# A change to a kernel

A Trainium2 kernel in raw Bass. Each change is traced through the code before it is run; then its result is given, and at the end why.

## The inputs

From the reference program:

~~~python
D_MODEL = 1024
BATCH = 1
SEQ = 1024
DEPTH = 1
N_META = 16
HGRN_HEAD_V = 128
HGRN_WIDTH = D_MODEL // 2
HGRN_HEADS = HGRN_WIDTH // HGRN_HEAD_V
HGRN_EXPAND = 128
HGRN_KDIM = HGRN_HEADS * HGRN_EXPAND
CHUNK = 64
POOL_WINDOWS = (2, 4, 8, 16)
POOL_GROUPS = len(POOL_WINDOWS)
POOL_WIDTH = D_MODEL // 2
POOL_GROUP_DIM = POOL_WIDTH // POOL_GROUPS
D_FF = 2816
CONV_WIDTH = 3
EPS = 1e-6
LOG_FLOOR = 1e-30
SPLITS = (HGRN_KDIM, HGRN_KDIM, HGRN_WIDTH, HGRN_WIDTH, POOL_WIDTH, D_MODEL, D_MODEL)
IN_COLS = sum(SPLITS)
ATT_HEADS = 8
ATT_KV_HEADS = 2
ATT_HEAD_DIM = 64
ATT_GROUP = ATT_HEADS // ATT_KV_HEADS
WINDOW = 128
BLOCK = 128
ML_HEADS = 4
ML_HEAD_DIM = 128
ML_CHUNK = 64
CONV_WIDTH_2 = 4
MEM_LEN = 256
X_HEADS = 4
X_HEAD_DIM = 128
N_GROUPS = 4
EXPERTS_PER_GROUP = 8
N_EXPERTS = N_GROUPS * EXPERTS_PER_GROUP
TOP_K = 2
D_EXPERT = 512
MOE_BLOCK = 128
ATT_Q = ATT_HEADS * ATT_HEAD_DIM
ATT_KV = ATT_KV_HEADS * ATT_HEAD_DIM
ML_W = ML_HEADS * ML_HEAD_DIM
def setup_inputs(seed=0):
    out = dict(first_inputs(seed))
    for name, value in second_inputs(seed + 1).items():
        if name != "x":
            out[name + "_2"] = value
    return out
def setup_inputs(seed=0):
    import zlib
    import numpy as np
    out = dict(_drawn_inputs(seed))
    spreads = {}
    factors = {'ffn_conv_b': 3.187,
     'conv_b_2': 7.349,
     'att_sinks_2': 3.051,
     'norm_att_out_2': 5.505,
     'norm_ml_out_2': 5.01,
     'norm_cross_2': 8.0,
     'norm_mem_2': 8.0,
     'norm_ffn_2': 4.099,
     'b_router_group_2': 5.819,
     'b_router_expert_2': 6.589,
     'norm_final_2': 2.815}
    for name, (base, spread) in spreads.items():
        noise = np.random.default_rng([zlib.crc32(name.encode()), seed]).standard_normal(out[name].shape)
        drawn = base * np.exp(spread * noise) if base else spread * noise
        out[name] = __import__('jax').numpy.asarray(drawn.astype(out[name].dtype))
    for name, factor in factors.items():
        out[name] = (out[name] * factor).astype(out[name].dtype)
    return out
~~~

## The kernel

This version passes the check below. Parts that the changes do not touch are left out, as marked.

~~~python
from contextlib import ExitStack
import concourse.bass as bass
from concourse import mybir
F32 = mybir.dt.float32
F32R = mybir.dt.float32r
I32 = mybir.dt.int32
U32 = mybir.dt.uint32
ALU = mybir.AluOpType
ACT = mybir.ActivationFunctionType
AX = mybir.AxisListType
ds = bass.ds
P = 128
D = 1024
KD = D // P
SEQ = 1024
META = 16
HEAD = P - META
WIDE = SEQ + P
CHUNKS = WIDE // P
# ... lines 20 to 27 left out
BANK = 512
# ... lines 29 to 39 left out
QH, DH = 8, 64
WIN = 128
NB = SEQ // P
# ... lines 43 to 45 left out
NE, NG, EPG = 32, 4, 8
# ... lines 47 to 50 left out
ROUTER = NG + NE
# ... lines 52 to 57 left out
def buffer(ctx, nc, name, shape, dt=F32, side="left"):
    return ctx.enter_context(nc.sbuf_tensor(name, shape, dt, side=side))
# ... lines 60 to 66 left out
    at, out = 0, {}
    for name, _, n in VECS:
# ... lines 69 to 75 left out
def product(pe, out, w, x, c, n, made=None):
    (wh, wl), (xh, xl) = w, x
    tiles = wh.shape[1]
    for t in range(tiles):
        if made is not None:
            pe.wait_ge(made, t + 1)
        pe.matmul(out, wh[:, t, :], xh[t][:, c:c + n], start=t == 0, stop=False)
# ... lines 83 to 88 stand in the diff
    def __init__(self, ctx, nc, name, used, raw, hi, lo):
        self.loaded0, self.loaded1, self.hi_made, self.lo_made = sems(ctx, nc, name, "w_in0 w_in1 w_hi w_lo")
        self.raw, self.hi, self.lo = raw, hi, lo
# ... lines 92 to 95 left out
    def high(self, act, n, s, round_):
# ... lines 97 to 99 left out
        act.copy(self.hi[:, s, :, :], self.raw[:, s, :, :]).then_inc(self.hi_made, 1)
# ... lines 101 to 105 left out
def inverse_root(act, sums, out, eps, log_made, made, n=1, at=0, width=D):
# ... lines 107 to 122 left out
def stage_load(nc, ctx, A, K, bank, h0, u, h0_dram, v_d, raw, w_in, early):
# ... lines 124 to 130 left out
    ident, ones, vec, level, causal, sums_d = (K[n] for n in ("ident", "ones", "vec", "level", "causal", "reset"))
# ... lines 132 to 134 left out
    BLOCKS = NB + 1
    with ExitStack() as inner:
# ... lines 137 to 142 left out
        ss = buffer(inner, nc, "l_ss", [P, 3, BLOCKS])
# ... lines 144 to 164 left out
        def _(sp):
# ... lines 166 to 182 left out
            sp.dma_start(gain[:, :], A["mix_norm_pre"].to_broadcast([P, D])).then_inc(gain_in, 16)
# ... lines 184 to 189 left out
            for name, source, n in VECS:
                a = A[source]
                c = VEC[name]
                if name == "norm_att":
                    for e in range(2):
                        sp.dma_start(rows[c % P:c % P + n, c // P, e * DH:(e + 1) * DH],
                                     a[:, e * n * DH:(e + 1) * n * DH].rearrange("o (j d) -> (o j) d", d=DH)).then_inc(rows_in, 16)
# ... lines 197 to 222 left out
        def _(pool):
            pool.memset(ident[:, :], 0.0).then_inc(ident_zero, 1)
            pool.wait_ge(ident_zero, 1)
            pool.affine_select(ident[:, :], ident[:, :], [[-1, P]], ALU.not_equal, 1.0, base=0, channel_multiplier=1).then_inc(ident_made, 1)
            pool.memset(rows[:, :, :], 0.0).then_inc(rows_zero, 1)
            pool.memset(ones[:, :], 1.0).then_inc(made, 1)
# ... lines 229 to 383 left out
def stage_hgrn_in(nc, ctx, A, K, bank, u, q_d, k_d, lf_d, raw, wh, wl, w_in, early):
# ... lines 385 to 391 left out
    with ExitStack() as inner:
# ... lines 393 to 469 left out
        def _(dve):
            count = 0
            def then(ins):
                nonlocal count
                count += 1
                ins.then_inc(chain, 1)
                dve.wait_ge(chain, count)
# ... lines 477 to 492 left out
            for i, (kind, t) in enumerate(INPUTS):
# ... lines 494 to 498 left out
                lt = ls[:, t % 2, HEAD:]
# ... lines 500 to 523 left out
def stage_recur(nc, ctx, A, K, bank, u, q_d, k_d, lf_d, v_d, o, sig_d, pool_d, raw, wh, wl, pool_rows, proj):
# ... lines 525 to 530 left out
    ident, level, reset = K["ident"], K["level"], K["reset"]
# ... lines 532 to 538 left out
    with ExitStack() as inner:
# ... lines 540 to 566 left out
        def _(sp):
# ... lines 568 to 575 left out
            def chunk(c):
                if c >= 2:
                    sp.wait_ge(o_mm, c - 1)
                sp.dma_start(kc[:, c % 2, :], k_d[c].rearrange("p h t -> p (h t)")).then_inc(qk_in[c % 2], 16)
                sp.dma_start(qc[:, c % 2, :], q_d[c].rearrange("p h t -> p (h t)")).then_inc(qk_in[c % 2], 16)
                sp.dma_start(vc[:, c % 2, :], v_d[c]).then_inc(v_in[c % 2], 16)
# ... lines 582 to 617 left out
        def _(pe):
            def dense(e):
                if e >= PARTS:
                    return
                n, to, c, size = part(e)
# ... lines 623 to 672 left out
            def then(ins):
                nonlocal chained
                chained += 1
                ins.then_inc(pool_chain, 1)
                dve.wait_ge(pool_chain, chained)
# ... lines 678 to 776 left out
        def _(act):
# ... lines 778 to 790 left out
            def keep(e):
                if e < 0 or e >= PARTS:
                    return
                n, to, _, size = part(e)
# ... lines 795 to 837 left out
def stage_branches(nc, ctx, A, K, bank, o, sig_d, pool_d, op, pz, z, zh, pooled, proj):
# ... lines 839 to 843 left out
    ones, vec, eps = K["ones"], K["vec"], K["eps"]
# ... lines 845 to 852 left out
    with ExitStack() as inner:
# ... lines 854 to 912 left out
        def _(act):
# ... lines 914 to 924 left out
            def root(q):
# ... lines 926 to 1108 left out
def stage_ffn(nc, ctx, A, K, bank, y, acc, h, h_store, u, inner_, raw, w_in, wh, wl, down_raw, down_in):
# ... lines 1110 to 1114 left out
    vec, ones, eps = K["vec"], K["ones"], K["eps"]
# ... lines 1116 to 1118 left out
    after = [vec[:, VEC["ffn_pre"] + k:VEC["ffn_pre"] + k + 1] for k in range(KD)]
# ... lines 1120 to 1280 left out
def stage_down(nc, ctx, A, K, bank, hidden, y, acc, h, h_load, raw, w_in, wh, wl):
# ... lines 1282 to 1285 left out
    with ExitStack() as inner:
# ... lines 1287 to 1359 left out
        def _(act):
            def high(half, k, s, n_in, made=False):
# ... lines 1362 to 1366 left out
                act.copy(xh[:, s, :], part).then_inc(hi_made, 1)
# ... lines 1368 to 1406 left out
def stage_in2(nc, ctx, A, K, bank, y, h, h_store, u, qa, ka, va, qk, vm, og, cols, dist, sinks, rows_d):
    (gin0, gin1, w0, w1, misc, g_hi, g_lo, g_used, gmm, sig_made, g_kept, hi_made, lo_made, mm, taken, conv, conv_used, cleared,
     gates_made, rturned, act_rows, rows, aturned, cols_made, rows_out, made, logs, rstd_made, scaled, h_made, sq_made, sq_used, u_hi, u_lo, logs2,
     rstd2, turned2, rcol_made, stored) = sems(
        ctx, nc, "i", "gin0 gin1 w0 w1 misc g_hi g_lo g_used gmm sig_made g_kept hi_made lo_made mm taken conv conv_used cleared "
        "gates_made rturned act_rows rows aturned cols_made rows_out made logs rstd_made scaled h_made sq_made sq_used u_hi u_lo logs2 "
        "rstd2 turned2 rcol_made stored")
    g_in, w_in = (gin0, gin1), (w0, w1)
    ident, vec, reset, ones, eps = K["ident"], K["vec"], K["reset"], K["ones"], K["eps"]
# ... lines 1416 to 1423 left out
    with ExitStack() as inner:
        raw = buffer(inner, nc, "i_raw", [P, KD * WIDTHS2[0]])
        wh = buffer(inner, nc, "i_w_hi", [P, KD * WIDTHS2[0]], F32R)
# ... lines 1427 to 1432 stand in the diff
        v_rows, q_rows = vm[0:ML_H, 0:4 * SEQ], qa[0:ML_H, :, :].rearrange("p k t -> p (k t)")
        gi, lf, m_, negm = (v_rows[:, j * SEQ:(j + 1) * SEQ] for j in range(4))
        b, a = (q_rows[:, j * SEQ:(j + 1) * SEQ] for j in range(2))
        row2 = q_rows[:, 2 * SEQ:4 * SEQ].rearrange("p (c r t) -> p c r t", r=2, t=P)
        v_heads = vm[:, :].rearrange("p (c h t) -> p c h t", c=NB, h=ML_H)
        rstd, token = va[:, 1:, :].rearrange("p c t -> p (c t)"), ka[:, P:P + SEQ]
# ... lines 1439 to 1448 left out
        def _(sp):
            def load_group(n):
                for h in range(2):
                    half, at = slice(4 * h, 4 * h + 4), 0
                    for c, size in GROUPS2[n]:
                        sp.dma_start(group(raw, n)[:, half, at:at + size], w[:, half, c:c + size]).then_inc(g_in[h], 16)
# ... lines 1455 to 1461 stand in the diff
            sp.wait_ge(g_lo, KD)
            for n in range(TILES2):
                if n >= 2:
                    sp.wait_ge(lo_made, n - 1)
                to = slot(raw, n)
                if n < QTILE:
                    sp.dma_start(to, w[:, :, 768 + n * P:768 + (n + 1) * P]).then_inc(w_in[n % 2], 16)
                elif n < KTILE:
                    for e in range(2):
                        c = (n - QTILE + 4 * e) * DH
                        sp.dma_start(to[:, :, e * DH:(e + 1) * DH], w[:, :, c:c + DH]).then_inc(w_in[n % 2], 16)
                else:
                    sp.dma_start(to, w[:, :, 4 * P:5 * P]).then_inc(w_in[n % 2], 16)
# ... lines 1475 to 1565 left out
        def _(act):
            def high_group(n, k):
# ... lines 1568 to 1575 left out
                act.copy(group(wh, n)[:, k, :], group(raw, n)[:, k, :]).then_inc(g_hi, 1)
            def high(n):
# ... lines 1578 to 1582 left out
                act.copy(slot(wh, n), slot(raw, n)).then_inc(hi_made, 1)
# ... lines 1584 to 1607 left out
            for j in range(2):
                act.activation(lf[:, j * BANK:(j + 1) * BANK], bank[6 + j][0:ML_H, :], ACT.Abs).then_inc(act_rows, 1)
            for n in range(QTILE):
                high(n + 2)
                if n == 0:
                    act.wait_ge(act_rows, 2)
                    act.activation(lf, lf, ACT.Exp, scale=-1.0).then_inc(act_rows, 1)
                    act.wait_ge(act_rows, 3)
                    act.activation(lf, lf, ACT.Ln, bias=1.0).then_inc(act_rows, 1)
# ... lines 1617 to 1629 left out
        def _(dve):
            chained = 0
            def then(ins):
                nonlocal chained
                chained += 1
                ins.then_inc(rows, 1)
                dve.wait_ge(rows, chained)
# ... lines 1637 to 1665 left out
            def convolve(n):
# ... lines 1667 to 1671 left out
                dve.tensor_scalar(t0, g[:, 0:SEQ], taps[:, 0, n:n + 1], vec[:, cb + n:cb + n + 1], ALU.mult, ALU.add).then_inc(conv, 1)
# ... lines 1673 to 1676 left out
            def rows_first():
# ... lines 1678 to 1680 left out
                dve.wait_ge(act_rows, 4)
# ... lines 1682 to 1697 left out
            dve.memset(ka[:, 0:P], 0.0)
# ... lines 1699 to 1713 left out
            dve.wait_ge(turned2, 1)
            dve.tensor_copy(rcol[:, :], wide_bank(0)[:, BANK - NB:BANK]).then_inc(rcol_made, 1)
# ... lines 1716 to 1721 stand in the diff
            low(1)
            for n in range(QTILE):
# ... lines 1724 to 1748 left out
def stage_mixers(nc, ctx, A, K, bank, qa, ka, va, qk, vm, og, cols, dist, sinks, rows_d, mk, mv, mem_rows, w_in):
    (scored, logit, maxed, exped, root, turned, pt_kept, pvmm, small, spread, inverse_kept, scaled, sq_made, sums, logs, rstd_made, placed, v_wide) = sems(
# ... lines 1751 to 1760 left out
    ident, ones, vec, eps, causal = (K[n] for n in ("ident", "ones", "vec", "eps", "causal"))
    KEYS = 2 * WIN
    SC = P ** -0.5
    S, T = bank[0:2], bank[2:4]
# ... lines 1765 to 1767 left out
    with ExitStack() as inner:
        lg = buffer(inner, nc, "logits", [P, 2, QH, KEYS])
        pt = buffer(inner, nc, "probs_t", [P, 2, QH, P])
        mx = buffer(inner, nc, "row_max", [P, 2, 3, QH])
        den = buffer(inner, nc, "row_den", [P, 2, 2, QH])
        vz = buffer(inner, nc, "values_wide", [P, CHUNKS, 2, P])
# ... lines 1774 to 1793 left out
        def head(h):
            return slice(h * P, (h + 1) * P)
        def wide(h):
            return slice(h * VW, h * VW + P + 1)
# ... lines 1798 to 1800 left out
            return U[:, h * VW:h * VW + P + 1] if h < ML_H - 1 else N[:, 2 * VW:2 * VW + P + 1]
        def with_sum(c, h):
# ... lines 1803 to 1808 stand in the diff
                if c == 2:
                    sp.dma_start(mem_rows[:, :, :], A["mem_2"][0].rearrange("(b p) d -> p b d", p=P)).then_inc(mem_in, 16)
# ... lines 1811 to 1821 left out
                sp.dma_start(bc[:, c % 2, :, :], rows_d[c:c + 1, :, :, :].rearrange("a r h t -> a r (h t)").to_broadcast([P, 2, BANK])).then_inc(bc_in[c % 2], 16)
        @block.gpsimd
        def _(pool):
            ones_column = vm[:, :].rearrange("p (c h t) -> p c h t", c=NB, h=ML_H)[:, :, :, P:P + 1]
            pool.memset(ones_column, 1.0).then_inc(v_ones, 1)
            pool.memset(vz[:, :, :, :], 0.0).then_inc(v_wide, 1)
            pool.wait_ge(v_wide, 1)
            for kv in range(2):
                half = slice(kv * DH, (kv + 1) * DH)
                pool.tensor_copy(vz[:, :, kv, half], va[:, :, half]).then_inc(v_wide, 1)
# ... lines 1832 to 1847 stand in the diff
                for h in range(ML_H):
                    m = pe.matmul(M[:, head(h)], qk[:, 4 + h, chunk(c)], qk[:, h, chunk(c)], start=True, stop=True)
                m.then_inc(fmm, 1)
            def keys(c):
                if c:
                    pe.wait_ge(pt_kept, 4 * c)
                for h in range(ML_H):
                    m = pe.transpose(T[0][:, head(h)], qk[:, 4 + h, chunk(c)], ident[:, :])
# ... lines 1856 to 1897 left out
            def turn(n):
                for g in range(4):
# ... lines 1900 to 1909 left out
                    for r in range(4):
                        m = pe.transpose(T[1 - g % 2][:, r * P:(r + 1) * P], lg[:, n % 2, 2 * g + r // 2, (r % 2) * P:(r % 2 + 1) * P], ident[:, :])
                    m.then_inc(turned, 1)
            def weigh(n):
                if n == 0:
                    pe.wait_ge(v_wide, 3)
# ... lines 1916 to 1930 stand in the diff
                pe.wait_ge(sq_made, n + 1)
                pe.wait_ge(kv_kept, n + 1)
                for j in range(4):
                    m = pe.matmul(F[:, MEM:MEM + P], ones[:, :], att_sq[:, head(j)], start=j == 0, stop=j == 3)
                m.then_inc(sums, 1)
            def h_back(c):
# ... lines 1937 to 1939 left out
                else:
                    pe.wait_ge(pt_kept, 4 * NB)
# ... lines 1942 to 1950 stand in the diff
                if i < LAST:
                    scores(i + 1, (0, 1))
# ... lines 1953 to 1959 left out
                if i < LAST:
                    scores(i + 1, (2, 3))
# ... lines 1962 to 1977 left out
            att_sums(LAST)
        @block.vector
# ... lines 1980 to 1992 stand in the diff
                dve.wait_ge(logit, 4 * n + 2 * f + 2)
                dve.tensor_reduce(mx[:, s, 0, part], lg[:, s, part, :], AX.X, ALU.max).then_inc(maxed, 1)
                dve.wait_ge(maxed, made + 1)
                dve.tensor_tensor(mx[:, s, 0, part], mx[:, s, 0, part], sinks[:, part], ALU.max).then_inc(maxed, 1)
                dve.wait_ge(maxed, made + 2)
                dve.tensor_scalar(mx[:, s, 1, part], mx[:, s, 0, part], -1.0, None, ALU.mult)
                dve.tensor_tensor(mx[:, s, 2, part], sinks[:, part], mx[:, s, 0, part], ALU.subtract).then_inc(maxed, 1)
            def front(c):
# ... lines 2001 to 2005 left out
                dve.tensor_tensor(r0, r0, causal[:, :].unsqueeze(1).to_broadcast([P, ML_H, P]), ALU.add).then_inc(rm_made, 1)
            def queries(c):
# ... lines 2008 to 2010 left out
                dve.scalar_tensor_tensor(heads(qw[:, :]), qk[:, 0:4, chunk(c)], SC, heads(bc[:, c % 2, 1, :]), ALU.mult, ALU.mult).then_inc(q_made, 1)
# ... lines 2012 to 2054 left out
            def keep(n):
                for g in range(4):
# ... lines 2057 to 2059 left out
                    dve.tensor_copy(pt[:, :, 2 * g:2 * g + 2, :].rearrange("p r h t -> p h r t"), T[1 - g % 2][:, :].rearrange("p (h r t) -> p h r t", h=2, r=2)).then_inc(pt_kept, 1)
            def finish(n):
                s = n % 2
                dve.wait_ge(exped, 8 * n + 8)
                dve.wait_ge(root, n + 1)
                dve.tensor_tensor(den[:, s, 0, :], den[:, s, 0, :], mx[:, s, 2, :], ALU.add).then_inc(small, 1)
                dve.wait_ge(small, 2 * n + 1)
                dve.reciprocal(den[:, s, 1, :], den[:, s, 0, :]).then_inc(small, 1)
                dve.wait_ge(small, 2 * n + 2)
            def scale(n):
                dve.wait_ge(pvmm, n + 1)
                dve.wait_ge(inverse_kept, n + 1)
                if n >= 2:
                    dve.wait_ge(placed, n - 1)
                dve.tensor_tensor(att[:, n % 2, :], inverse_row[:, :], T[1][:, :], ALU.mult).then_inc(scaled, 1)
            def place(n):
                dve.wait_ge(rstd_made, n + 1)
                dve.tensor_tensor(qa[:, :, chunk(n)], heads(att[:, n % 2, :]), att_r[:, :].unsqueeze(1).to_broadcast([P, 4, P]), ALU.mult).then_inc(placed, 1)
# ... lines 2078 to 2116 left out
        def _(act):
# ... lines 2118 to 2126 left out
            def exponentials(n, f):
                s = n % 2
                act.wait_ge(maxed, 6 * n + 3 * f + 3)
                for h in range(4 * f, 4 * f + 4):
                    act.activation(lg[:, s, h, :], lg[:, s, h, :], ACT.Exp, bias=mx[:, s, 1, h:h + 1], accum_out=den[:, s, 0, h:h + 1]).then_inc(exped, 1)
                if f:
                    act.activation(mx[:, s, 2, :], mx[:, s, 2, :], ACT.Exp).then_inc(root, 1)
            def keep_inverse(n):
# ... lines 2135 to 2137 left out
                act.copy(inverse_row[:, :], S[0][:, :]).then_inc(inverse_kept, 1)
# ... lines 2139 to 2141 left out
            def att_root(n):
# ... lines 2143 to 2145 left out
                act.activation(att_r[:, :], F[:, MEM:MEM + P], ACT.Ln, bias=eps[:, 0:1], scale=1.0 / (QH * DH)).then_inc(logs, 1)
# ... lines 2147 to 2206 left out
XH = 4
OUT2_LOADS = 48
def load_out2(sp, A, raw, w_in, n):
    source = A["w_out_2"][0][:, n * P:(n + 1) * P]
    to = raw.rearrange("p (k n) -> p k n", k=KD)
    for e in range(2):
        half = source[e * 4 * DH:(e + 1) * 4 * DH, :].rearrange("(j d) n -> d j n", d=DH)
        sp.dma_start(to[e * DH:(e + 1) * DH, 0:4, :], half).then_inc(w_in, 16)
    sp.dma_start(to[:, 4:KD, :], source[8 * DH:, :].rearrange("(k p) n -> p k n", p=P)).then_inc(w_in, 16)
def stage_out2(nc, ctx, A, K, bank, qa, h, h_load, uh, ul, acc, raw, wh, wl, w_in):
# ... lines 2217 to 2221 left out
    after = [vec[:, VEC["norm_cross"] + k:VEC["norm_cross"] + k + 1] for k in range(KD)]
# ... lines 2223 to 2231 left out
    with ExitStack() as inner:
# ... lines 2233 to 2236 left out
        def _(sp):
# ... lines 2238 to 2247 left out
            sp.dma_start(h[:, 4:KD, BANK:SEQ], h_load[:, 4:KD, BANK:SEQ]).then_inc(hb_high, 16)
# ... lines 2249 to 2251 left out
            sp.dma_start(h[:, 0:4, BANK:SEQ], h_load[:, 0:4, BANK:SEQ]).then_inc(hb_low, 16)
# ... lines 2253 to 2255 left out
                sp.wait_ge(w_lo, TILES + n - 1)
                sp.dma_start(raw[:, n, :].rearrange("p (k n) -> p k n", k=KD), wq[:, :, n * P:(n + 1) * P]).then_inc(w_in[n], 16)
# ... lines 2258 to 2263 stand in the diff
                else:
                    pe.wait_ge(w_lo, n + 1)
# ... lines 2266 to 2305 left out
        def _(act):
            def x_high(n):
# ... lines 2308 to 2314 left out
                else:
                    act.copy(xh[:, k, :], x(n)).then_inc(x_hi, 1)
            def high(n):
# ... lines 2318 to 2320 left out
                act.copy(wh[:, n % 2, :], raw[:, n % 2, :]).then_inc(w_hi, 1)
# ... lines 2322 to 2358 left out
def stage_cross(nc, ctx, A, K, bank, h, uh, ul, acc, mk, mv, raw, first_hi, first_lo, w_in, wr, br, router_gain):
# ... lines 2360 to 2363 left out
    ident, ones, eps, vec = K["ident"], K["ones"], K["eps"], K["vec"]
# ... lines 2365 to 2369 left out
    with ExitStack() as inner:
# ... lines 2371 to 2375 left out
        pt = buffer(inner, nc, "x_probs_t", [P, 2 * XH, P])
        mx = buffer(inner, nc, "x_max", [P, 2, XH])
        den = buffer(inner, nc, "x_den", [P, 2, 2, XH])
# ... lines 2379 to 2387 left out
        def _(sp):
# ... lines 2389 to 2396 left out
            sp.dma_start(wr[:, :, 0:NG], A["w_router_group_2"][0].rearrange("(k p) n -> p k n", p=P)).then_inc(router_in, 16)
            sp.dma_start(wr[:, :, NG:ROUTER], A["w_router_expert_2"][0].rearrange("(k p) n -> p k n", p=P)).then_inc(router_in, 16)
            sp.dma_start(br[:, 0:NG], A["b_router_group_2"].to_broadcast([P, NG])).then_inc(router_in, 16)
            sp.dma_start(br[:, NG:ROUTER], A["b_router_expert_2"].to_broadcast([P, NE])).then_inc(router_in, 16)
            sp.dma_start(router_gain[:, :], A["norm_ffn_2"].to_broadcast([P, D])).then_inc(router_in, 16)
# ... lines 2402 to 2407 left out
        def _(pe):
# ... lines 2409 to 2416 left out
            def scores(n):
                pe.wait_ge(q_kept, 4 if n < 4 else 8)
                if n >= 2:
                    pe.wait_ge(exped, 4 * n - 4)
                for j in range(XH):
                    m = pe.matmul(bank[n % 2 * 2 + j // 2][:, (j % 2) * MEM:(j % 2 + 1) * MEM], q[:, j, n * P:(n + 1) * P], mk[:, j, :], start=True, stop=True)
                m.then_inc(scored, 1)
            def turn(n):
                pe.wait_ge(probs, n + 1)
# ... lines 2426 to 2457 left out
            for c in range(NB):
                m = pe.matmul(bank[3][:, c:c + 1], acc[:, c * P:(c + 1) * P], ones[:, 0:1], start=True, stop=True)
            m.then_inc(summed, 1)
            query(0, 2)
            query(0, 3)
            scores(0)
# ... lines 2464 to 2469 stand in the diff
                attend(n)
                scores(n + 2)
            turn(3)
            attend(3)
            scores(5)
            project(0, 0)
            for n in range(4, 7):
# ... lines 2477 to 2479 left out
                if n < 6:
                    scores(n + 2)
# ... lines 2482 to 2490 left out
        def _(dve):
            def maxima(n):
                s = n % 2
                dve.wait_ge(scored, n + 1)
# ... lines 2495 to 2499 left out
            def normalize(n):
                s = n % 2
                dve.wait_ge(exped, 4 * n + 4)
                dve.reciprocal(den[:, s, 1, :], den[:, s, 0, :]).then_inc(inverted, 1)
                dve.wait_ge(inverted, n + 1)
                dve.tensor_tensor(pr[:, s, :, :], pr[:, s, :, :], den[:, s, 1, :].unsqueeze(2).to_broadcast([P, XH, MEM]), ALU.mult).then_inc(probs, 1)
            def keep_turned(n):
                if n:
                    dve.wait_ge(omm, n)
                for g in range(2):
                    dve.wait_ge(turned, 2 * n + g + 1)
                    dve.tensor_copy(pt[:, 4 * g:4 * g + 4, :], bank[4 + g][:, :].rearrange("p (h t) -> p h t", h=4)).then_inc(pt_kept, 1)
# ... lines 2512 to 2547 left out
        def _(act):
            def high(n):
# ... lines 2550 to 2552 left out
                act.copy(wh[n % 4], raw[:, n % 2, :]).then_inc(hi_made, 1)
            def keep_query(e, t):
                act.wait_ge(qmm, 4 * e + t + 1)
                act.copy(q[:, t, e * BANK:(e + 1) * BANK], bank[4 + t if e == 0 else 7][:, :]).then_inc(q_kept, 1)
            def exponentials(n):
# ... lines 2558 to 2561 left out
                for j in range(XH):
                    act.activation(pr[:, s, j, :], bank[2 * s + j // 2][:, (j % 2) * MEM:(j % 2 + 1) * MEM], ACT.Exp, scale=rstd[:, 2, n:n + 1],
                                   bias=mx[:, s, j:j + 1], accum_out=den[:, s, 0, j:j + 1]).then_inc(exped, 1)
            def attended_high(n):
                act.wait_ge(omm, n + 1)
                act.copy(attended(uh, n), bank[6][:, :].rearrange("p (h t) -> p h t", h=XH)).then_inc(co_hi, 1)
# ... lines 2568 to 2600 left out
def stage_route(nc, ctx, A, K, bank, h, gates, assigned, token, table, xn_d, wr, br, gain, raw, pieces_in):
    (turned, x_kept, x_half, lmm, squared, roots, xn_made, stored_a, stored_b, stored_c, stored_d, rmm, cnt, iotas, rows, act_rows, marked, weighed, listed, lt_kept, l_turned) = sems(
        ctx, nc, "r", "turned x_kept x_half lmm squared roots xn_made stored_a stored_b stored_c stored_d rmm cnt iotas rows act_rows marked weighed listed lt_kept l_turned")
    ident, ones, eps, lower = (K[n] for n in ("ident", "ones", "eps", "lower"))
# ... lines 2605 to 2615 stand in the diff
        tt = buffer(inner, nc, "r_tmp", [P, NB, NE])
        oh1 = buffer(inner, nc, "r_first", [P, NB, NE])
        oh2 = buffer(inner, nc, "r_second", [P, NB, NE])
        both = buffer(inner, nc, "r_both", [P, NB + 1, NE])
        before = buffer(inner, nc, "r_before", [P, NB, NE])
# ... lines 2621 to 2649 left out
        def _(pool):
            pool.iota(iota[:, :], [[1, P]], base=0, channel_multiplier=0, allow_small_or_imprecise_dtypes=True).then_inc(iotas, 1)
            pool.iota(begins[:, :], [[P, MAXB]], base=0, channel_multiplier=0, allow_small_or_imprecise_dtypes=True).then_inc(iotas, 1)
            pool.iota(own[:, :], [[P, 2 * NB]], base=-2 * SEQ, channel_multiplier=1, allow_small_or_imprecise_dtypes=True).then_inc(iotas, 1)
            pool.iota(spare[:, :], [[1, 1]], base=2 * SEQ, channel_multiplier=1, allow_small_or_imprecise_dtypes=True).then_inc(iotas, 1)
# ... lines 2655 to 2661 stand in the diff
                logits(0, k)
            for b in range(NB):
                block_of = rows_of(h, b)
# ... lines 2665 to 2668 left out
                for k in range(KD):
                    m = pe.transpose(bank[2 * (b % 2) + k // 4][:, (k % 4) * P:(k % 4 + 1) * P], block_of[:, k, :], ident[:, :])
                m.then_inc(turned, 1)
                if b < NB // 2:
# ... lines 2673 to 2683 stand in the diff
                if c == NB:
                    pe.wait_ge(weighed, 1)
                m = pe.matmul(bank[7][:, 0:MAXB], at_place[:, c, :], in_block[:, c, :], start=c == 0, stop=c == 2 * NB - 1)
            m.then_inc(listed, 1)
        @block.scalar
        def _(act):
            act.preload_act_table_set(LN_EXP)
            for b in range(NB):
# ... lines 2692 to 2698 stand in the diff
                x.then_inc(x_kept, 1)
                act.wait_ge(x_kept, b + 1)
# ... lines 2701 to 2704 left out
                act.activation(sq[:, :].rearrange("p (k t) -> p k t", t=P), rows_of(h, b), ACT.Square, accum_out=ss[:, 0, b:b + 1]).then_inc(squared, 1)
                if b % 2:
                    act.wait_ge(squared, b + 1)
                    act.activation(ss[:, 1, b - 1:b + 1], ss[:, 0, b - 1:b + 1], ACT.Ln, bias=eps[:, 0:1], scale=1.0 / D).then_inc(roots, 1)
                    act.wait_ge(roots, b)
                    act.activation(ss[:, 2, b - 1:b + 1], ss[:, 1, b - 1:b + 1], ACT.Exp, scale=-0.5).then_inc(roots, 1)
            act.wait_ge(act_rows, 1)
            act.activation(g4b[:, :, :], g4b[:, :, :], ACT.Exp).then_inc(act_rows, 1)
            act.wait_ge(act_rows, 3)
            act.activation(sm[:, 6, :], sm[:, 6, :], ACT.Exp).then_inc(act_rows, 1)
        @block.vector
        def _(dve):
            n = 0
            def then(ins):
                nonlocal n
                n += 1
                ins.then_inc(rows, 1)
                dve.wait_ge(rows, n)
            def over(ap, m):
                return ap.unsqueeze(2).to_broadcast([P, NB, m])
# ... lines 2725 to 2729 left out
            def normed(b):
# ... lines 2731 to 2736 left out
                dve.scalar_tensor_tensor(xn[:, b % 4, :].rearrange("p (k j q) -> p j q k", k=KD, j=KD), rows_of(h, b).rearrange("p j (q k) -> p j q k", k=KD),
                                         ss[:, 2, b:b + 1], gain[:, :].rearrange("p (j q k) -> p j q k", j=KD, k=KD), ALU.mult, ALU.mult).then_inc(xn_made, 1)
# ... lines 2739 to 2751 left out
            keep_half(7)
            normed(4)
            normed(5)
            dve.wait_ge(roots, NB)
            dve.wait_ge(l_turned, NB)
            then(dve.tensor_tensor(lg[:, :, :], bank[4][:, 0:NB * ROUTER].rearrange("p (b n) -> p b n", n=ROUTER), over(ss[:, 2, :], ROUTER), ALU.mult))
            then(dve.tensor_tensor(lg[:, :, :], lg[:, :, :], along(br[:, :], ROUTER), ALU.add))
            then(dve.tensor_reduce(sm[:, 0, :], lg[:, :, 0:NG], AX.X, ALU.max))
            dve.tensor_tensor(g4b[:, :, :], lg[:, :, 0:NG], over(sm[:, 0, :], NG), ALU.subtract).then_inc(act_rows, 1)
            then(dve.tensor_tensor(g4[:, :, :], lg[:, :, 0:NG], over(sm[:, 0, :], NG), ALU.is_equal))
            then(dve.scalar_tensor_tensor(g4[:, :, :], g4[:, :, :], -BIG, along(iota[:, 0:NG], NG), ALU.mult, ALU.add))
            then(dve.tensor_reduce(sm[:, 1, :], g4[:, :, :], AX.X, ALU.min))
            then(dve.tensor_scalar(sm[:, 1, :], sm[:, 1, :], BIG, None, ALU.add))
            then(dve.tensor_tensor(g4[:, :, :], over(sm[:, 1, :], NG), along(iota[:, 0:NG], NG), ALU.is_equal))
            then(dve.tensor_scalar(g4[:, :, :], g4[:, :, :], -NEG, NEG, ALU.mult, ALU.add))
            then(dve.tensor_tensor(em[:, :, :].rearrange("p b (g e) -> p b g e", g=NG), lg[:, :, NG:ROUTER].rearrange("p b (g e) -> p b g e", g=NG),
                                   g4[:, :, :].unsqueeze(3).to_broadcast([P, NB, NG, EPG]), ALU.add))
            for j, (src, oh) in enumerate(((em, oh1), (em2, oh2))):
                then(dve.tensor_reduce(sm[:, 2 + j, :], src[:, :, :], AX.X, ALU.max))
                then(dve.tensor_tensor(tt[:, :, :], src[:, :, :], over(sm[:, 2 + j, :], NE), ALU.is_equal))
# ... lines 2772 to 2774 left out
                then(dve.tensor_tensor(oh[:, :, :], over(sm[:, 4, :], NE), along(iota[:, 0:NE], NE), ALU.is_equal))
                if j == 0:
                    then(dve.scalar_tensor_tensor(em2[:, :, :], oh[:, :, :], 2 * NEG, em[:, :, :], ALU.mult, ALU.add))
            dve.wait_ge(act_rows, 2)
            dve.tensor_tensor(sm[:, 6, :], sm[:, 3, :], sm[:, 2, :], ALU.subtract).then_inc(act_rows, 1)
            then(dve.tensor_reduce(sm[:, 5, :], g4b[:, :, :], AX.X, ALU.add))
            dve.wait_ge(act_rows, 4)
# ... lines 2782 to 2844 left out
def stage_experts(nc, ctx, A, K, bank, assigned, token, table, xn_d, y_d, raw, pieces_in, h, gates, out):
# ... lines 2846 to 2852 left out
    ident, eps = K["ident"], K["eps"]
    with ExitStack() as inner:
# ... lines 2855 to 2866 left out
        ss = buffer(inner, nc, "y_ss", [P, 3, NB])
        from_ = buffer(inner, nc, "k_from", [P, 2], I32)
        to = buffer(inner, nc, "k_to", [P, 2], I32)
# ... lines 2870 to 2879 left out
        def _(sp):
# ... lines 2881 to 2886 left out
            sp.dma_start(gain[:, :], A["norm_final_2"].rearrange("(a d) -> a d", a=1).to_broadcast([P, D])).then_inc(gain_in, 16)
# ... lines 2888 to 2902 left out
            for b in range(NB):
                if b >= RAW:
                    sp.wait_ge(mixed, b - RAW + 1)
                for j in range(2):
                    sp.dma_start(raw[:, b % RAW, j * D:(j + 1) * D], y_d[j * SEQ + b * P:j * SEQ + (b + 1) * P, :]).then_inc(loaded[b % RAW], 16)
# ... lines 2908 to 2957 left out
        def _(pe):
# ... lines 2959 to 2983 left out
            def hidden_rows(b):
                pe.wait_ge(hb_made, b + 1)
                pe.wait_ge(h_lo, b)
                for k in range(KE):
                    m = pe.transpose(bank[4][:, k * P:(k + 1) * P], hb[:, k * P:(k + 1) * P], ident[:, :])
                m.then_inc(hturned, 1)
            def body(b, n_in, s, q0):
# ... lines 2991 to 2999 left out
                pe.wait_ge(y_kept_a, b - 1)
                pe.wait_ge(y_kept_b, b - 1)
# ... lines 3002 to 3008 stand in the diff
            rows(1, 1)
            pe.wait_ge(hb_made, 1)
            for k in range(KE):
                m = pe.transpose(bank[4][:, k * P:(k + 1) * P], hb[:, k * P:(k + 1) * P], ident[:, :])
# ... lines 3013 to 3032 left out
        def _(act):
            loops = act.value_load(table[0:1, PAIRS:PAIRS + 1], min_val=NE // 2 - 1, max_val=MAXB // 2 - 1)
            def high(turn, r, q, fresh=False):
# ... lines 3036 to 3039 left out
                act.copy(wh[:, q, :], raw[:, r, :]).then_inc(hi_made, 1)
            def rows_high(b):
                act.wait_ge(turned, b + 1)
                for h in range(2):
                    act.copy(xh[:, KE * h:KE * h + KE, :], tiles(bank[h][:, :])).then_inc(x_hi, 1)
            def hidden_high(b):
                act.wait_ge(hturned, b + 1)
                act.copy(hh[:, :, :], tiles(bank[4][:, :])).then_inc(h_hi, 1)
# ... lines 3048 to 3050 left out
            def keep(b, s, n_done):
                act.wait_ge(used, n_done)
                act.wait_ge(y_stored, b + 1)
                act.copy(y[:, s, 0:BANK], bank[5][:, :]).then_inc(y_kept_a, 1)
# ... lines 3055 to 3082 left out
            for b in range(NB):
# ... lines 3084 to 3086 left out
                act.activation(wide(sq[:, :]), rows_of(h, b), ACT.Square, accum_out=ss[:, 0, b:b + 1]).then_inc(squared, 1)
                act.wait_ge(squared, 3 * b + 1)
                act.activation(ss[:, 1, b:b + 1], ss[:, 0, b:b + 1], ACT.Ln, bias=eps[:, 0:1], scale=1.0 / D).then_inc(squared, 1)
                act.wait_ge(squared, 3 * b + 2)
                act.activation(ss[:, 2, b:b + 1], ss[:, 1, b:b + 1], ACT.Exp, scale=-0.5).then_inc(squared, 1)
# ... lines 3092 to 3159 left out
def program(nc, A, out):
# ... lines 3161 to 3170 left out
    with ExitStack() as ctx:
        K = constants(ctx, nc)
        buffer(ctx, nc, "edge", [P, 2 * LINE - 8], side="right")
        bank = [ctx.enter_context(nc.psum_tensor(f"bank{j}", [P, BANK], F32)) for j in range(8)]
        before = nc.snapshot_sems()
# ... lines 3176 to 3201 left out
        with ExitStack() as ffn:
# ... lines 3203 to 3224 left out
            qa = buffer(att, nc, "qa", [P, 4, SEQ], side="right")
            vm = buffer(mixers, nc, "vm", [P, NB * ML_H * VW], side="right")
            ka = buffer(mixers, nc, "ka", [P, WIDE], side="right")
# ... lines 3228 to 3232 left out
        with mixers:
# ... lines 3234 to 3236 left out
            sinks = buffer(mixers, nc, "sinks", [P, QH], side="right")
# ... lines 3238 to 3246 left out
        with memory:
# ... lines 3248 to 3252 left out
            wr = buffer(router, nc, "r_w", [P, KD, ROUTER], side="right")
# ... lines 3254 to 3283 left out
~~~

## The check

Each version is built for the chip and then run in the instruction-level simulator with its race detector on. The run must end, and the outputs must be finite and agree with the reference within bounds. A version can fail by a data race, a semaphore race, a deadlock, NaN or inf, wrong values, a read of memory that it has not written, or a refusal by the build. The simulator fills memory that was never written with NaN and refuses most reads of bytes that still belong to an earlier tile.

## Change 1, to the kernel above

~~~diff
--- before.py
+++ after.py
@@ -83,6 +83,9 @@
         pe.matmul(out, wh[:, t, :], xl[t][:, c:c + n], start=False, stop=False)
         m = pe.matmul(out, wl[:, t, :], xh[t][:, c:c + n], start=False, stop=t == tiles - 1)
     return m
+def constant_products(pe, K, out, n):
+    for _ in range(n):
+        pe.matmul(out[:, :], K["ones"][:, :], K["reset"][:, :], start=True, stop=True)
 def tiles_of(x):
     return [x[:, t, :] for t in range(x.shape[1])]
 class Weights:
@@ -1427,6 +1430,7 @@
         wl = buffer(inner, nc, "i_w_lo", [P, KD * WIDTHS2[0]], F32R)
         g = buffer(inner, nc, "i_conv_in", [P, AHEAD + SEQ])
         gb = buffer(inner, nc, "i_gate_bias", [P, 2 * ML_H])
+        loaded_sinks = buffer(inner, nc, "i_sinks", [P, QH])
         gt = buffer(inner, nc, "i_gates", [P, NB, 2 * ML_H])
         rcol = buffer(inner, nc, "i_rstd_cols", [P, NB])
         block = inner.enter_context(nc.Block())
@@ -1455,7 +1459,7 @@
                         at += size
             load_group(0)
             sp.dma_start(gb[:, :], A["b_gates_2"].to_broadcast([P, 2 * ML_H])).then_inc(misc, 16)
-            sp.dma_start(sinks[:, :], A["att_sinks_2"].to_broadcast([P, QH])).then_inc(misc, 16)
+            sp.dma_start(loaded_sinks[:, :], A["att_sinks_2"].to_broadcast([P, QH])).then_inc(misc, 16)
             for k in range(0, KD, 2):
                 sp.wait_ge(h_made, k + 2)
                 sp.dma_start(h_store[:, k:k + 2, :], h[:, k:k + 2, :]).then_inc(stored, 16)
@@ -1716,6 +1720,7 @@
             dve.wait_ge(h_made, KD)
             dve.wait_ge(stored, 16 * (KD // 2))
             dve.wait_ge(misc, 32)
+            dve.tensor_copy(sinks[:, :].rearrange("p (g r) -> p g r", r=2), loaded_sinks[:, :].rearrange("p (r g) -> p g r", r=2))
             dve.wait_ge(sig_made, NB)
             dve.tensor_tensor(gt[:, :, :], gt[:, :, :], gb[:, :].unsqueeze(1).to_broadcast([P, NB, 2 * ML_H]), ALU.add).then_inc(gates_made, 1)
             low(0)
@@ -1803,6 +1808,8 @@
             return vm[:, (c * ML_H + h) * VW:(c * ML_H + h) * VW + P + 1]
         def chunk(c):
             return slice(c * P, (c + 1) * P)
+        def score(g, r):
+            return S[r][:, g % 2 * KEYS:(g % 2 + 1) * KEYS]
         @block.sync
         def _(sp):
             for c in range(NB):
@@ -1832,16 +1839,15 @@
         @block.tensor
         def _(pe):
             def scores(n, groups):
+                if groups[0] == 0 and n >= 2:
+                    pe.wait_ge(inverse_kept, n - 1)
+                if 4 * n + groups[0] >= 2:
+                    pe.wait_ge(logit, 4 * n + groups[0])
                 for g in groups:
-                    if g == 0 and n >= 2:
-                        pe.wait_ge(inverse_kept, n - 1)
-                    if 4 * n + g >= 2:
-                        pe.wait_ge(logit, 4 * n + g - 1)
                     for r in range(2):
-                        h = 2 * g + r
-                        part = slice(h // 4 * DH, (h // 4 + 1) * DH)
-                        m = pe.matmul(S[g % 2][:, r * KEYS:(r + 1) * KEYS], qa[part, h % 4, chunk(n)], ka[part, n * P:n * P + KEYS], start=True, stop=True)
-                    m.then_inc(scored, 1)
+                        part = slice(r * DH, (r + 1) * DH)
+                        m = pe.matmul(score(g, r), qa[part, g, chunk(n)], ka[part, n * P:n * P + KEYS], start=True, stop=True)
+                m.then_inc(scored, 2)
             def decays(c):
                 if c:
                     pe.wait_ge(state, c + 1)
@@ -1916,15 +1922,16 @@
                 pe.wait_ge(pt_kept, 4 * n + 4)
                 for kv in range(2):
                     for r in range(2):
-                        m = pe.matmul(T[1][:, :], vz[:, n + r, kv, :], pt[:, r, kv * 4:kv * 4 + 4, :], start=kv == r == 0, stop=kv == r == 1)
+                        probs = pt[:, r, :, :].rearrange("p (g e) t -> p e g t", e=2)[:, kv]
+                        m = pe.matmul(T[1][:, :], vz[:, n + r, kv, :], probs, start=kv == r == 0, stop=kv == r == 1)
                 m.then_inc(pvmm, 1)
             def spread_inverse(n):
                 pe.wait_ge(small, 2 * n + 2)
                 if n < LAST:
-                    pe.wait_ge(logit, 4 * n + 7)
+                    pe.wait_ge(logit, 4 * n + 8)
                 for j in range(4):
                     for e in range(2):
-                        inverse = den[:, n % 2, 1, 4 * e + j:4 * e + j + 1].to_broadcast([P, DH])
+                        inverse = den[:, n % 2, 1, 2 * j + e:2 * j + e + 1].to_broadcast([P, DH])
                         m = pe.matmul(S[0][e * DH:(e + 1) * DH, head(j)], inverse, ident[:, :], start=True, stop=True)
                 m.then_inc(spread, 1)
             def att_sums(n):
@@ -1942,9 +1949,10 @@
                 for h in range(ML_H):
                     m = pe.transpose(T[0][:, head(h)], h2[:, head(h)], ident[:, :])
                 m.then_inc(hback, 1)
-            scores(0, range(4))
+            scores(0, (0, 1))
             decays(0)
             keys(0)
+            scores(0, (2, 3))
             for i in range(NB):
                 if i:
                     h_back(i - 1)
@@ -1980,13 +1988,13 @@
         def _(dve):
             def logits(n, groups):
                 d = dist[:, 0 if n == 0 else 1, :]
+                dve.wait_ge(scored, 4 * n + groups[1] + 1)
                 for g in groups:
-                    dve.wait_ge(scored, 4 * n + g + 1)
                     if n >= 2 and g == 0:
                         dve.wait_ge(turned, 4 * n - 4)
                     for r in range(2):
-                        h = 2 * g + r
-                        m = dve.scalar_tensor_tensor(lg[:, n % 2, h, :], d, -(2.0 ** (-8.0 * (h + 1) / QH)), S[g % 2][:, r * KEYS:(r + 1) * KEYS], ALU.mult, ALU.add)
+                        h = g + 4 * r
+                        m = dve.scalar_tensor_tensor(lg[:, n % 2, 2 * g + r, :], d, -(2.0 ** (-8.0 * (h + 1) / QH)), score(g, r), ALU.mult, ALU.add)
                     m.then_inc(logit, 1)
             def maxima(n, f):
                 s, part, made = n % 2, slice(4 * f, 4 * f + 4), 3 * (2 * n + f)
@@ -2258,6 +2266,7 @@
         @block.tensor
         def _(pe):
             pe.sem_inc(made, 2)
+            constant_products(pe, K, bank[0], 4)
             for n in range(TILES):
                 if n < 2:
                     pe.wait_ge(first_lo, n + 1)
@@ -2464,6 +2473,7 @@
             query(1, 0)
             pe.wait_ge(logs, 1)
             scores(1)
+            constant_products(pe, K, bank[4], 3)
             for n in range(3):
                 turn(n)
                 query(1, n + 1)
@@ -2605,11 +2615,14 @@
     stored = (stored_a, stored_b, stored_c, stored_d)
     SHARED = (0, 1, 4, 6, 7)
     BIG = 64.0
+    QUARTER = SEQ // 4
+    def logit_rows(q):
+        return slice(q % 2 * (P // 2), q % 2 * (P // 2) + ROUTER)
     with ExitStack() as inner:
         sq = buffer(inner, nc, "r_sq", [P, D])
         xn = buffer(inner, nc, "r_xn", [P, 4, D])
         ss = buffer(inner, nc, "r_ss", [P, 3, NB])
-        lt = buffer(inner, nc, "r_logit_cols", [ROUTER, SEQ])
+        lt = buffer(inner, nc, "r_logit_cols", [P, SEQ])
         lg = buffer(inner, nc, "r_logits", [P, NB, ROUTER])
         em = buffer(inner, nc, "r_em", [P, NB, NE])
         em2 = buffer(inner, nc, "r_em2", [P, NB, NE])
@@ -2655,7 +2668,8 @@
         @block.tensor
         def _(pe):
             def logits(e, k):
-                m = pe.matmul(bank[5 + e][0:ROUTER, :], wr[:, k, :], h[:, k, e * BANK:(e + 1) * BANK], start=k == 0, stop=k == KD - 1)
+                for q in (2 * e, 2 * e + 1):
+                    m = pe.matmul(bank[5 + e][logit_rows(q), 0:QUARTER], wr[:, k, :], h[:, k, q * QUARTER:(q + 1) * QUARTER], start=k == 0, stop=k == KD - 1)
                 if k == KD - 1:
                     m.then_inc(lmm, 1)
             for k in range(KD):
@@ -2673,11 +2687,15 @@
                     logits(1, 2 * b)
                     logits(1, 2 * b + 1)
                 pe.wait_ge(lt_kept, b // 4 + 1)
-                pe.transpose(bank[4][:, b * ROUTER:(b + 1) * ROUTER], lt[:, b * P:(b + 1) * P], ident[0:ROUTER, 0:ROUTER]).then_inc(l_turned, 1)
+                part = logit_rows(b // 2)
+                pe.transpose(bank[4][:, b * ROUTER:(b + 1) * ROUTER], lt[part, b * P:(b + 1) * P], ident[part, part]).then_inc(l_turned, 1)
+            pe.wait_ge(act_rows, 1)
+            constant_products(pe, K, bank[7], 9)
             pe.wait_ge(rmm, 1)
             pe.matmul(bank[5][:, 0:NB * NE], lower[:, :], both[:, 0:NB, :], start=True, stop=False)
             pe.matmul(bank[5][:, 0:NB * NE], ones[:, :], before[:, :, :], start=False, stop=True).then_inc(cnt, 1)
             pe.matmul(bank[6][:, 0:NE], ones[:, :], both[:, NB, :], start=True, stop=True).then_inc(cnt, 1)
+            constant_products(pe, K, bank[7], 9)
             for c in range(2 * NB):
                 if c % 4 == 0:
                     pe.wait_ge(marked, c // 4 + 1)
@@ -2692,7 +2710,9 @@
                 if b % 4 == 0:
                     e = b // 4
                     act.wait_ge(lmm, e + 1)
-                    act.copy(lt[:, e * BANK:(e + 1) * BANK], bank[5 + e][0:ROUTER, :]).then_inc(lt_kept, 1)
+                    for q in (2 * e, 2 * e + 1):
+                        x = act.copy(lt[logit_rows(q), q * QUARTER:(q + 1) * QUARTER], bank[5 + e][logit_rows(q), 0:QUARTER])
+                    x.then_inc(lt_kept, 1)
                 act.wait_ge(turned, b + 1)
                 for j in range(1 if b in SHARED else 2):
                     x = act.copy(rows_of(h, b)[:, 4 * j:4 * j + 4, :], bank[2 * (b % 2) + j][:, :].rearrange("p (k t) -> p k t", t=P))
@@ -3002,7 +3022,9 @@
                 for j in range(2):
                     narrow(b, 2 + j, (q0 + 4 + j) % SPLIT, j)
                 hidden_rows(b)
+            constant_products(pe, K, bank[7], 5)
             rows(1, 0)
+            constant_products(pe, K, bank[7], 3)
             pe.wait_ge(x_lo, 2)
             for j in range(4):
                 widen(0, j, j, j)
~~~

### Trace

1. Hunks in order.
- New helper `constant_products`: fp32 matmuls of `K["ones"]` and `K["reset"]` into a bank, no semaphore.
- `stage_in2`: new `loaded_sinks` [P, 8]; the DMA goes there; VectorE permutes it into `sinks` after `misc` 32.
- `stage_mixers`: `score(g, r)` is `S[r]`, column half g%2. `scores` waits once per call and adds 2 to `scored`. `weigh`, `spread_inverse` and `logits` are re-indexed. `scores(0, range(4))` is split around `decays(0)` and `keys(0)`.
- `stage_out2`, `stage_cross`, `stage_route`, `stage_experts`: constant products into banks 0, 4, 7 and 7.
- `stage_route`: logits split into quarters on partitions 0:36 and 64:100 of banks 5 and 6; `lt` is [P, SEQ]; transposes and ACT copies follow.

2. Head order. Old head h lives in `qa` half h//4, tile h%4. The new code reads half r, tile g, so h = g + 4r, as `h = g + 4 * r` says for the slope. `ka[part]` takes half r, the KV head h//4. Position in `lg` is 2g+r. Sinks: `(g r)` on the left and `(r g)` on the right give sinks[2g+r] = loaded[4r+g], which is head h. The copy of g=3, r=1 takes loaded[7] into sinks[7]; g=1, r=0 takes loaded[1] into sinks[2]. `misc` 32 is two DMAs of 16, and both must be full. The values are read in the next stage.

3. Do the consumers use positions? `maxima` and `exponentials` slice by position, with sinks permuted alike. `keep` puts positions 2g, 2g+1 in `pt`. `weigh` picks `(g e) -> e g`, index kv: positions kv, 2+kv, 4+kv, 6+kv, which are heads 4kv+0..3. Output column j and half kv match the former layout. The moving operand is [P, 4, P], 512 columns, one bank. `spread_inverse` reads 2j+e into half e, column j: head 4e+j. All agree.

4. Row tiles. K is 64 in `scores`, with r=0 on rows 0:64 and r=1 on rows 64:128, which can run together. The Trainium skill's PSUM page says different row tiles must not write one bank at once. Here r=0 always writes `S[0]` and r=1 always `S[1]`, so they never share one. Each product is a single start/stop, so clearing bits over the bank harms nothing. The increment sits on the last matmul; the TensorE page has matmuls complete in program order.

5. Counts. scores(0,(0,1)): no wait, `scored` 2; logits needs 0+1+1 = 2. scores(0,(2,3)): waits `logit` 2, `scored` 4; logits needs 4. scores(3,(0,1)): waits `inverse_kept` 2 and `logit` 12, all groups of n=2; `scored` 14, logits needs 14. scores(7,(2,3)): waits `logit` 30, `scored` 32, logits needs 32. Both banks are rewritten per call, and the wait covers both earlier groups, so the overwrite is ordered.
The calls of `logits` are left out. A four-group call would wait too little, since it takes only `groups[1]`; nothing printed shows one. The step of 2 on a compute semaphore is unusual: the skill's short rule names 1. The kernel already uses `pe.sem_inc(made, 2)`, though that is not an engine-attached increment, so a small doubt remains.

6. `S[0]` and the inverse. `spread_inverse(n)` writes `S[0]`. Under the new layout `S[0]` holds r=0 of groups 2 and 3 of n+1, so the last reader is logit 4n+8; the wait is now 4n+8. Can this hang? The old 4n+7 already needed scores(n+1,(2,3)) issued first, and that call now supplies both groups together; DVE's g=3 needs nothing further. For n=LAST, `small` follows `exped`, which follows every logit. The next writer, scores(n+2,(0,1)), waits `inverse_kept` n+1, counting inverse n. Ordered.

7. Start of the mixers. PE issues scores(0,(0,1)), `decays(0)`, `keys(0)`, then scores(0,(2,3)), which waits `logit` 2. If DVE begins with logits, `scored` 2 is there. `decays` and the printed part of `keys` wait on nothing at c=0. The tail of `keys` and the DVE order are left out. No cycle appears.

8. Constant products. `ones[:, :]` serves as a 128-column stationary elsewhere; the shape of `reset` is left out and must be 512 columns. Both are constants written in the first stage. Cross: bank 4 was read by `keep_query` for e=0, t=0; scores(0) waited `q_kept` 4, so that read is over; `query(1,0)` uses bank 7 and `turn` comes later on PE. Route: bank 7's printed use is the `listed` group, later on PE and starting with start=True. The wait on `act_rows` 1 is met by DVE's first increment, which needs `l_turned` 8, already issued. Increments 1 to 4 of that semaphore are chained between DVE and ACT. Out2: at block start, before any product. Experts: the products precede the loops, and any reader of bank 7 would need a later PE result.

9. Route logits. q=0,1 for e=0 write bank 5 at 0:36 and 64:100, columns 0:256; q=2,3 likewise in bank 6. Does the second start=True clear the first group? The zero region is the quadrants written: 0:64 against 64:128. They are disjoint, and different column tiles may share a bank. The second matmul carries `lmm`, and completes last.
ACT copies partitions 0:36 and 64:100 to the same partitions of `lt`, columns q*256; the second copy signals and ACT is FIFO.

10. Transposes. b=0,1 read rows 0:36 at columns 0..255; b=2,3 rows 64:100 at 256..511; b=7 has q=3, rows 64:100, columns 896..1023. All were written by the copies above, and `lt_kept` b//4+1 covers them. `ident[64:100, 64:100]` is an identity block starting on the same partition as `lt`. Row tiles change between b=1 and b=2 while both write bank 4: is that a collision? Eight full 128-row transposes of `block_of` stand between them, occupying both row tiles, and matmuls finish in order. The same holds at b=4 and b=6. The `lt` growth is in partitions only, and `loaded_sinks` adds 32 bytes before padding.

11. Weighing. No printed line yields a fault. The riskiest new access is `spread_inverse` overwriting `S[0]` while group 3's r=0 score may be unread; `pe.wait_ge(logit, 4 * n + 8)` closes it. Remaining doubts are the shape of `reset`, unseen `logits` calls, the increment of 2, and the row-tile switch in bank 4. The forecast is a pass.

Verdict before the run: it passes the check (chance of passing: 84 in 100).

### Result

The version failed with a data race.

~~~text
PsumBankConflict: PSUM bank conflict (core 0): PE WRITE(bank4) and the earlier PE WRITE(bank4) both use PSUM bank 4, partitions 0-31, and nothing orders them: the earlier instruction is PE instruction #10836 and engine PE is only synchronized with PE instructions through #10818. PSUM collision: two Tensor Engine matmuls from different row tiles (stationary operands at SBUF partitions 0 and 64, tiling mode 64x128) write the same PSUM bank quadrant (partitions 0-127 and 0-127) without ordering. The PE array runs different row tiles of one tiling mode concurrently; on trn2 this is NRT error 1004 (PSUM_COLLISION) at 4 or more fp32 columns per matmul and silently wrong sums at 1-2 columns.
Prior Instruction I-14477 :  PE Matmult wait:S[r_lt_kept]>=1 out=[dt.float32@bank4_set+36:[[512, 128], [1, 36]]] in=[dt.float32@ident_set:[[128, 36], [1, 36]], dt.float32@r_logit_cols_set+128:[[1024, 36], [1, 128]]] start_tensor_calc=True stop_tensor_calc=True is_transpose=True tile_size=(64, 128) tile_position=(0, 0)  update:S[r_l_turned]++1
Current Instruction I-14493 :  PE Matmult wait:S[r_lt_kept]>=1 out=[dt.float32@bank4_set+72:[[512, 128], [1, 36]]] in=[dt.float32@ident_set+8256:[[128, 36], [1, 36]], dt.float32@r_logit_cols_set+65792:[[1024, 36], [1, 128]]] start_tensor_calc=True stop_tensor_calc=True is_transpose=True tile_size=(64, 128) tile_position=(64, 0)  update:S[r_l_turned]++1
~~~

## Trying a fix

The two writes in the message are the transposes of `lt` for b=1 and b=2. Output offsets 36 and 72 are b * ROUTER; the later reads `lt` at 65792 = 64 * 1024 + 256 and `ident` at 8256 = 64 * 128 + 64. So `part = logit_rows(b // 2)` moves from row tile (0, 0) to (64, 0) while both write bank 4. Step 10 relied on the full transposes between them, but the check does not count those as ordering. Both transposes wait `r_lt_kept` 1, an ACT copy that precedes either, so PE is synchronized through #10818, not #10836. A repair must make PE wait for the earlier transposes' completion at each switch. The switches at b=4 and b=6 have the same slip. A wait on `l_turned` keeps the quarter layout and the contiguous block that VectorE reads from bank 4.

~~~diff
--- before.py
+++ after.py
@@ -2688,4 +2688,6 @@
                     logits(1, 2 * b + 1)
                 pe.wait_ge(lt_kept, b // 4 + 1)
+                if b and b % 2 == 0:
+                    pe.wait_ge(l_turned, b)
                 part = logit_rows(b // 2)
                 pe.transpose(bank[4][:, b * ROUTER:(b + 1) * ROUTER], lt[part, b * P:(b + 1) * P], ident[part, part]).then_inc(l_turned, 1)
~~~

Before b=2, 4 and 6, `l_turned` reaches exactly b through transposes already issued, so the wait counts every earlier write of the other row tile and cannot deadlock. Later increments follow the wait on PE, and VectorE still waits for NB. Space and counts are unchanged. The remaining risk is a second fault in the later parts, such as the constant products in bank 7 or the experts stage, which the first message hid. Chance of passing: 88 in 100.

The patched version passed the check.

The run confirms that `pe.wait_ge(l_turned, b)` at b=2, 4 and 6 orders the row tiles; the patched version was not run on a chip. It cures the fault and keeps the quarters. The try's "must make PE wait" is too strict: giving each row tile its own PSUM bank would also keep the writes apart, but it would split the block in bank 4 that VectorE reads. The cause's "so PE is synchronized through #10818" does not follow: `lt_kept` 1 covers only `logits(0, ...)`, at least 26 PE instructions before #10836, and #10818 is only 18 before it. The later point must come from another wait, and the printed lines do not show which. No second place shows.

## Why change 1 failed

The deciding rule is in the message and on the Trainium skill's PSUM page: different row tiles of one tiling mode may not write one bank × quadrant unsynchronised, disjoint columns or not. Before the change every transpose of `lt` read from partition 0, so one row tile did all the writing and queue order was enough.

The page and the message give harm on a chip where such writes meet. Whether the full-height transposes and logit products between them keep them apart is not settled; that case is not run.

The trace in hindsight. Step 10 reached the exact pair and closed it wrongly: "Eight full 128-row transposes of `block_of` stand between them, occupying both row tiles, and matmuls finish in order." It assumed that intervening work on the same queue counts as ordering, where the check wants a wait that covers the earlier write. The printed `bank[4]`, the two values of `part` and a lone `pe.wait_ge(lt_kept, b // 4 + 1)` showed the missing order. Step 10 also missed the four matmuls of `logits(1, 4)` and `logits(1, 5)` in between.

Step 4 applied the right rule to `score(g, r)`, where r selects the bank; step 10 did not apply it to bank 4. Step 11 listed the switch only as a remaining doubt. Its sentence "No printed line yields a fault" was false, and the access it called riskiest, `spread_inverse`, was not the one reported. The patched version left that access as it was and passed.

To carry over. When a change moves some TensorE operands to another start partition, list the PSUM bank written by each row tile. If two row tiles of one tiling mode share a bank × quadrant, give each its own bank or look for a semaphore wait covering the earlier write or an explicit drain between the two, and do not accept queue order or full-height matmuls in between as that order.
